# A change to a kernel

A Trainium2 kernel in raw Bass. Each change is traced through the code before it is run; then its result is given, and at the end why.

## The inputs

From the reference program:

~~~python
D_MODEL = 1024
BATCH = 1
SEQ = 256
DEPTH = 2
HEAD_DIM = 64
MIX_WIDTH = D_MODEL
N_HEADS_A = (MIX_WIDTH // 2) // (2 * HEAD_DIM)
DV_A = 2 * HEAD_DIM
N_HEADS_B = (MIX_WIDTH // 2) // HEAD_DIM
DILATED_PATTERNS = ((128, 1), (512, 4), (2048, 16))
N_HEADS_C = (MIX_WIDTH // 2) // HEAD_DIM
MOBA_BLOCK = 256
MOBA_TOPK = 3
MOBA_Q_CHUNK = 16
N_HEADS_D = (MIX_WIDTH // 2) // HEAD_DIM
FORGET_BIAS_INIT = 4.0
Q_BLOCK = 128
NUM_BUCKETS = 32
MAX_DISTANCE = 128
N_BIAS_HEADS = max(N_HEADS_A + N_HEADS_B, N_HEADS_C)
D_FF = -(-8 * D_MODEL // (3 * 256)) * 256
LN_EPS = 1e-5
DEEPNORM_ALPHA = (2 * DEPTH) ** 0.25
DEEPNORM_BETA = (8 * DEPTH) ** -0.25
ATTN_SCALE = HEAD_DIM ** -0.5
AB_SIZES = [N_HEADS_A * 2 * HEAD_DIM, N_HEADS_A * 2 * HEAD_DIM, N_HEADS_A * DV_A,
            N_HEADS_B * HEAD_DIM, N_HEADS_B * HEAD_DIM, N_HEADS_B * HEAD_DIM]
CD_SIZES = [N_HEADS_C * HEAD_DIM] * 3 + [N_HEADS_D * HEAD_DIM] * 3 + [N_HEADS_D]
IN_AB = sum(AB_SIZES)
def setup_inputs(seed=0):
    out = dict(first_inputs(seed))
    for name, value in second_inputs(seed + 1).items():
        if name != "x":
            out[name + "_2"] = value
    return out
def setup_inputs(seed=0):
    import zlib
    import numpy as np
    out = dict(_drawn_inputs(seed))
    spreads = {}
    factors = {'b_ada': 2.987,
     'diff_subln_g': 8.0,
     'forget_b': 24.696,
     'ssd_conv_b_2': 3.359,
     's5_a_re_2': 64.0,
     's5_b_re_2': 2.892,
     's5_b_im_2': 2.887,
     's5_c_re_2': 2.883,
     's5_c_im_2': 2.886,
     's5_b_glu_2': 8.0,
     'attn_q_norm_2': 8.0,
     'attn_k_norm_2': 8.0,
     'attn_rel_bias_2': 8.0,
     'pool_scale_2': 3.12}
    for name, (base, spread) in spreads.items():
        noise = np.random.default_rng([zlib.crc32(name.encode()), seed]).standard_normal(out[name].shape)
        drawn = base * np.exp(spread * noise) if base else spread * noise
        out[name] = jnp.asarray(drawn.astype(out[name].dtype))
    for name, factor in factors.items():
        out[name] = (out[name] * factor).astype(out[name].dtype)
    return out
~~~

## The kernel

This version passes the check below. Parts that the changes do not touch are left out, as marked.

~~~python
from contextlib import ExitStack
import numpy as np
import concourse.bass as bass
from concourse import mybir
F32 = mybir.dt.float32
F32R = mybir.dt.float32r
BF16 = mybir.dt.bfloat16
ACT = mybir.ActivationFunctionType
ALU = mybir.AluOpType
AX = mybir.AxisListType
P = 128
T = 256
TT = T // P
D = 1024
KC = D // P
# ... lines 16 to 30 left out
START, _n = {}, 0
for _name, _count in _PHASES:
    START[_name] = _n
    _n += _count
UNITS = _n
# ... lines 36 to 41 stand in the diff
    0, 16, 32, 48, 56, 88, 92, 96, 100, 104, 105, 106)
NCOL = 107
# ... lines 44 to 58 left out
    add = np.stack([causal] * 4 + [dilated] * 8 + [causal] * 8).astype(np.float32)
# ... lines 60 to 65 left out
def build_program(nc, a, out):
    ctx = ExitStack()
    with ctx:
        def sb(name, shape, dt=F32):
            return ctx.enter_context(nc.sbuf_tensor("s_" + name, shape, dt))
        def sem(name):
            return ctx.enter_context(nc.semaphore(name))
        bank = [ctx.enter_context(nc.psum_tensor(f"bank{i}", [P, 512], F32)) for i in range(8)]
# ... lines 74 to 78 left out
        hH = sb("hH", [P, KC, T], F32R)
        hL = sb("hL", [P, KC, T], F32R)
        mix = sb("mix", [P, 10368])
# ... lines 82 to 84 left out
        ident = sb("ident", [P, P])
        ones = sb("ones", [P, P])
        zeros = sb("zeros", [P, 640], BF16)
        cols = sb("cols", [P, NCOL])
        colC = sb("colC", [P, 48])
        adaC = sb("adaC", [P, 2, 32])
        flip = sb("flip", [P, P])
        lower = sb("lower", [P, P])
        upper = sb("upper", [P, P])
        silc = sb("silc", [P, KC])
        wsmall = sb("wsmall", [P, 2, KC, 8])
# ... lines 96 to 101 stand in the diff
            v = region[:, at:at + size]
# ... lines 103 to 116 left out
        lnv = carve(mix, 1024, 2, D)
# ... lines 118 to 121 left out
        raw_full = [sem(f"raw_full{i}") for i in range(RING)]
        ada_full = [sem(f"ada_full{i}") for i in range(2)]
        hi_ready, lo_ready, unit_used = sem("hi_ready"), sem("lo_ready"), sem("unit_used")
        proj_evac = sem("proj_evac")
        ada_step = [sem(f"ada_step{i}") for i in range(2)]
        ada_mm = [sem(f"ada_mm{i}") for i in range(2)]
# ... lines 128 to 134 stand in the diff
            sem(s) for s in ("s_ready", "s_max", "p_ready", "pT_ready", "pT_copied", "o_ready", "o_done"))
        var_ready, std_ready, ln_loaded, ln_used = (sem(s) for s in ("var_ready", "std_ready", "ln_loaded", "ln_used"))
        v_step, a_step, g_step, p_step = sem("v_step"), sem("a_step"), sem("g_step"), sem("p_step")
        setup_in, toep_out, toep_in, out_done = (sem(s) for s in ("setup_in", "toep_out", "toep_in", "out_done"))
        events = {}
        def ev(name):
            if name not in events:
                events[name] = sem("e_" + name)
            return events[name]
# ... lines 144 to 177 left out
        ones_col = ones[:, 0:1]
# ... lines 179 to 182 left out
        mv = carve(small, 56, 2, 2)
        std = carve(small, 60, 2)
        rstd = carve(small, 62, 2)
# ... lines 186 to 188 left out
        eps_ln = small[:, 136:137]
# ... lines 190 to 196 left out
        SET = 6144
# ... lines 198 to 200 left out
        addc = mix[0:20, SET + 640:SET + 1024]
        table = mix[0:NUM_BUCKETS, SET + 1024:SET + 1044]
        relrow = mix[0:8, SET + 1044:SET + 1301]
# ... lines 204 to 210 stand in the diff
        uT = carve(mix, 5144, 4, T)
        xsn = carve(mix, 6168, TT, 512)
        xdt = carve(mix, 7192, TT, 512)
# ... lines 214 to 236 left out
        def head_bcast(h):
            return ident[0:8, h:h + 1].to_broadcast([8, P])
        TRD, n_groups = {}, 0
# ... lines 240 to 249 stand in the diff
            pe.wait_ge(ev("dt_cum"), 1)
            for tt in range(TT):
                for i, src in enumerate((cumT, dtT)):
                    at = 16 * tt + 8 * i
# ... lines 254 to 260 left out
            for g in range(2):
                B, C = xbcT[:, 4 + g, :], xbcT[:, 6 + g, :]
                mm(bank[3 + g][:, 0:T], B[:, 0:P], C, start=True, stop=True)
                mm(bank[3 + g][:, T:T + P], B[:, P:T], C[:, P:T], start=True, stop=True).then_inc(ev("g_mm"), 1)
# ... lines 265 to 300 left out
            for o in range(4):
                if o >= 2:
                    pe.wait_ge(ev("sig_done"), o - 1)
# ... lines 304 to 310 stand in the diff
                A(xs, xs, ACT.Silu).then_inc(ev("xbc_silu"), 1)
            A(zn, zn, ACT.Silu).then_inc(ev("z_silu"), 1)
            act_e.wait_ge(ev("dtc_ready"), 1)
            act_e.wait_ge(ev("xs_tr"), 1)
            A(xsn[:, 0, :], bank[0][:], ACT.Copy)
            A(xsn[:, 1, :], bank[1][:], ACT.Copy).then_inc(ev("xsn_ready"), 1)
            act_e.wait_ge(ev("g_mm"), 2)
            A(G[:, 0, :], bank[3][:, 0:384], ACT.Copy)
            A(G[:, 1, :], bank[4][:, 0:384], ACT.Copy).then_inc(ev("g_ready"), 1)
            for h in range(8):
                act_e.wait_ge(ev("arg_done"), h + 1)
# ... lines 322 to 329 stand in the diff
            for o in range(4):
                act_e.wait_ge(ev("glu_mm"), o + 1)
                A(sig[:, o, :], bank[o % 2][:, 0:T], ACT.Sigmoid, bias=cols[:, C_GLUB + o:C_GLUB + o + 1])\
                    .then_inc(ev("sig_done"), 1)
            upper_part("o_even", 2)
            upper_part("o_even", 3)
        def even_dve(dve, step, split_py, transposed, lower_part):
            TTn, TS, STT = dve.tensor_tensor, dve.tensor_scalar, dve.scalar_tensor_tensor
# ... lines 338 to 340 left out
            STT(sp8[0], sp8[1], -1.0, sp8[1], ALU.mult, ALU.min).then_inc(ev("dt_abs"), 1)
# ... lines 342 to 398 left out
            for tt in range(TT):
                y = nat[:, tt, 0:512].rearrange("p (g d) -> p g d", g=2)
# ... lines 401 to 407 stand in the diff
                    .then_inc(ev("s5_y"), 1)
# ... lines 409 to 437 left out
        def odd_pe(pe, mm, transposed, attention):
            pe.wait_ge(proj_evac, PROJ["odd"] + 8 + EVAC0)
            for i, src in enumerate((qn, kn)):
                pe.wait_ge(ev("qk_norm"), i + 1)
                for c in range(4):
                    b = bank[2 * i + c // 2]
                    for tt in range(TT):
                        at = (c % 2) * T + tt * P
# ... lines 446 to 450 left out
            transposed("o_odd", nat, 4)
            pe.wait_ge(ev("pool_in"), 16)
            pe.wait_ge(ev("pooled"), 4)
# ... lines 454 to 460 stand in the diff
            for b in range(2):
                last = A(qT[:, 2 * b:2 * b + 2, :], bank[b][:].rearrange("p (c t) -> p c t", c=2), ACT.Copy,
# ... lines 463 to 470 stand in the diff
                         scale=cols[:, C_PSCALE + g:C_PSCALE + g + 1])
                if g % 2:
                    last.then_inc(t32_ready, 1)
            upper_part("o_odd", 2)
            upper_part("o_odd", 3)
        def odd_dve(dve, step, split_py, transposed, lower_part, attention):
            TTn, TS = dve.tensor_tensor, dve.tensor_scalar
# ... lines 478 to 496 left out
            dve.wait_ge(ev("band_mask"), 1)
# ... lines 498 to 504 stand in the diff
        pooled = [pool_s[0][:, 0, :], pool_s[1][:, 1, :], pool_s[2][:, 2, :], pool_s[0][:, 3, :]]
        def pooling(pool, step):
            pool.wait_ge(proj_evac, PROJ["odd"] + 8 + EVAC0)
            src, at = uTo, 0
# ... lines 509 to 513 left out
            for g, (w, z) in enumerate(zip(POOL_WINDOWS, pooled)):
                step(pool.tensor_scalar(z[:, 16:T], z[:, 16:T], 1.0 / w, None, ALU.mult))
                step(pool.tensor_tensor(z[:, 0:16], z[:, 0:16], poolc[:, 16 * g:16 * g + 16], ALU.mult))
                pool.tensor_tensor(z, z, uTo[:, g, :], ALU.subtract).then_inc(ev("pooled"), 1)
# ... lines 518 to 569 left out
        def _(pool):
            step = Chain(pool, g_step)
            def load(dst, src, s=setup_in):
                pool.dma_start(dst, src).then_inc(s, 16)
# ... lines 574 to 679 left out
        def _(act_e):
            step = Chain(act_e, a_step)
            A = act_e.activation
            def split(slot, n, turn):
# ... lines 684 to 686 left out
                act_e.wait_ge(unit_used, n + (USED0 - RING + 1))
                A(wH[:, slot, :], raw[:, slot, :], ACT.Copy).then_inc(hi_ready, 1)
            def split_py(n):
                split(n % RING, n, n // RING + 1)
            def ada_evac(slot, cnt, gdst=None, cdst=None, b=None):
                act_e.wait_ge(ada_mm[slot], cnt + 2)
                if gdst is not None:
                    A(gdst, bank[7][:], ACT.Copy, bias=1.0).then_inc(ada_out[slot], 1)
                else:
                    A(cdst, bank[b or (7, 3)[slot]][:, 0:4], ACT.Copy).then_inc(ada_out[slot], 1)
# ... lines 697 to 705 stand in the diff
                    with act_e.Fori(0, 2) as j:
                        it = m * 2 + j
                        for u in range(3):
                            n = n0 + u
                            act_e.wait_ge(unit_used, it * 3 + (n + USED0 + 1))
                            src = bank[4 + u][:].rearrange("p (a t) -> p a t", a=2)
                            if u == 0:
                                A(qT[:, bass.ds(it * 2, 2), :], src, ACT.Copy, scale=ATTN_SCALE).then_inc(proj_evac, 1)
                            elif u == 1:
                                A(kT[:, bass.ds(it * 2, 2), :], src, ACT.Copy).then_inc(proj_evac, 1)
                            else:
                                A(v[:, :, bass.ds(it * UC, UC)], src, ACT.Copy).then_inc(proj_evac, 1)
# ... lines 718 to 729 left out
            def attention(name):
# ... lines 731 to 747 left out
            def ffn(name, with_ada=False):
# ... lines 749 to 758 left out
                act_e.wait_ge(unit_used, n0 + USED0 + 2)
                hidden(0)
                split_py(n0 + 4)
                def body(i):
                    n = i * 3 + (n0 - 1)
                    s, turn = n0 + 2, i + ((n0 + 2) // RING + 1)
                    act_e.wait_ge(unit_used, n + (USED0 + 1))
# ... lines 766 to 770 left out
                if with_ada:
                    with act_e.Fori(0, 2) as m:
                        with act_e.Fori(0, 4) as j:
                            b = m * 4 + j
                            body(b + 1)
                            ada_evac(1, b + 6, cdst=adaC[:, 1, bass.ds(b * 4, 4)], b=7)
# ... lines 777 to 783 stand in the diff
                    src = mv[:, tt, 1:2] if scale is None else xss[:, tt:tt + 1]
                    A(std[:, tt:tt + 1], src, ACT.Sqrt, bias=eps, scale=scale or 1.0).then_inc(std_ready, 1)
            def load(dst, src):
                act_e.dma_start(dst, src).then_inc(ev("rows_in"), 16)
            act_e.dma_start(ident[:], a["k_ident"]).then_inc(ev("first_in"), 16)
# ... lines 789 to 795 left out
            for at, src in ((C_QN, a["attn_q_norm_2"]), (C_KN, a["attn_k_norm_2"])):
                load(rows[at:at + 1, 0:HD], src)
# ... lines 798 to 803 stand in the diff
            for b in range(4):
                ada_evac(b % 2, b // 2, cdst=adaC[:, 0, 4 * b:4 * b + 4])
# ... lines 806 to 812 left out
            A(small[0:8, 175:176], a8[:, 2:3], ACT.Exp).then_inc(ev("s5_dt"), 1)
            act_e.wait_ge(ev("s5_angle"), 1)
            step(A(s5c[:, 4, :], s5c[:, 7, :], ACT.Exp))
            A(s5c[:, 9, :], s5c[:, 8, :], ACT.Sin, scale=0.5).then_inc(ev("s5_sin"), 1)
            A(s5c[:, 1, :], s5c[:, 8, :], ACT.Sin).then_inc(ev("s5_sin"), 1)
            flipped("ab")
            e = 0
# ... lines 820 to 825 stand in the diff
                qkv(p, l)
                attention(p)
# ... lines 828 to 848 stand in the diff
                    act_e.wait_ge(ev("s5_tr"), 1)
                    A(RB[:, 0], bank[4][:].rearrange("p (m n) -> p m n", m=4), ACT.Copy)
# ... lines 851 to 857 stand in the diff
                    A(sp8[0], sp8[0], ACT.Ln, bias=1.0).then_inc(ev("dt_ln"), 1)
                for u in range(8):
                    n, k = START[p] + u, PROJ[p] + u
                    act_e.wait_ge(unit_used, n + USED0 + 1)
                    src = bank[4 + k % 3][:].rearrange("p (a t) -> p a t", a=2)
                    if l == 0:
                        dst = (zn[:, :, 256 * u:256 * u + 256] if u < 2 else
                               xpad[:, 2 * u - 4:2 * u - 2, 3:259] if u < 6 else uT[:, 2 * u - 12:2 * u - 10, :])
                    else:
                        dst = (qn, kn, v)[u // 2][:, :, 256 * (u % 2):256 * (u % 2) + 256] if u < 6 else \
                            uTo[:, 2 * u - 12:2 * u - 10, :]
# ... lines 869 to 881 stand in the diff
        def _(dve):
            step = Chain(dve, v_step)
            TTn, TS, STT = dve.tensor_tensor, dve.tensor_scalar, dve.scalar_tensor_tensor
            def split(slot, n):
# ... lines 886 to 888 left out
                TTn(wL[:, slot, :], raw[:, slot, :], wH[:, slot, :].bitcast(F32), ALU.subtract).then_inc(lo_ready, 1)
            def split_py(n):
                split(n % RING, n)
# ... lines 892 to 901 left out
            def lower_part(r, g):
# ... lines 903 to 910 stand in the diff
                    dve.wait_ge(tr_done, base + g + 1)
                    for c in (2 * g, 2 * g + 1):
                        src, dst = bank[4 + g][:, (c % 2) * T:(c % 2) * T + T], t32[:, c, :]
                        sc = scale(c) if scale else None
                        if offset:
                            last = TS(dst, src, sc, offset(c), ALU.mult, ALU.add)
                        elif sc is not None:
                            last = TS(dst, src, sc, None, ALU.mult)
                        else:
                            last = dve.tensor_copy(dst, src)
                    last.then_inc(t32_ready, 1)
                    if g:
                        lower_part(r, g - 1)
                lower_part(r, groups - 1)
# ... lines 925 to 935 left out
            def attention(name):
                g0, heads = HEAD0[name], HEADS[name]
                nfox = [0]
                def maxima(i):
# ... lines 940 to 955 left out
                    for tt, (lo, hi, bb) in enumerate(((0, 128, b0), (128, 384, b1))):
                        last = dve.tensor_tensor_reduce(out=sP[:, g % 3, lo:hi], in0=bank[g % 3][:, lo:hi], in1=bb,
                                                        scale=-1.0, scalar=3.0e38, op0=ALU.add, op1=ALU.min,
                                                        accum_out=mx[:, g % 3, tt:tt + 1])
                    last.then_inc(s_max, 1)
                def normalise(i):
# ... lines 962 to 968 left out
                    for tt in range(TT):
                        src, dst = bank[5 + g % 2][:, tt * dv:tt * dv + dv], nat[:, tt, oc:oc + dv]
# ... lines 971 to 983 left out
            def ffn(name, with_ada=False):
# ... lines 985 to 992 left out
                dve.wait_ge(unit_used, n0 + USED0 + 2)
                hidden(0, n0 + 4, (n0 + 4) % RING)
                def body(i):
# ... lines 996 to 999 left out
                    dve.wait_ge(unit_used, n + (USED0 + 3))
# ... lines 1001 to 1007 left out
# ... lines 1008 to 1019 stand in the diff
                    step(last)
                    step(STT(x[:, tt, :], x[:, tt, :], ALPHA, nat[:, tt, :], ALU.mult, ALU.add))
                    for h in range(2):
                        last = dve.bn_stats(stat[:, tt, 6 * h:6 * h + 6], x[:, tt, 512 * h:512 * h + 512])
                    step(last)
                    dve.bn_aggr(mv[:, tt, :], stat[:, tt, 0:12].rearrange("p (h s) -> p h s", h=2)).then_inc(var_ready, 1)
# ... lines 1026 to 1042 stand in the diff
                        if last:
                            ins.then_inc(ev("x_final"), 1)
                            continue
                        step(ins)
                    dve.tensor_tensor_reduce(out=nat[:, tt, :], in0=x[:, tt, :], in1=x[:, tt, :], scale=1.0, scalar=0.0,
                                             op0=ALU.mult, op1=ALU.add, accum_out=xss[:, tt:tt + 1]).then_inc(var_ready, 1)
                if last:
                    return
# ... lines 1051 to 1057 stand in the diff
            dve.memset(ones[:], 1.0)
            dve.memset(eps_ln, LN_EPS)
# ... lines 1060 to 1071 left out
            dve.wait_ge(setup_in, 16 * SETUP_LOADS)
            dve.wait_ge(ev("rows_in"), 16 * ROW_LOADS)
# ... lines 1074 to 1085 left out
            step(TTn(lam[0:1, 4:5], lam[0:1, 3:4], lam[0:1, 2:3], ALU.subtract))
            TS(lam[0:1, 5:6], lam[0:1, 4:5], -LAMBDA_INIT, None, ALU.add).then_inc(ev("lam_row"), 1)
# ... lines 1088 to 1093 stand in the diff
            TS(cols[:, C_QN:C_QN + 1], cols[:, C_QN:C_QN + 1], ATTN_SCALE, None, ALU.mult).then_inc(ev("cols_ready"), 1)
            ar, ai = colC[:, 0:16], colC[:, 16:32]
            co, si, fr, fi, mag, t5, dt, th, r, sh, t10, t11 = (s5c[:, n, :] for n in range(12))
# ... lines 1097 to 1119 left out
            step(TTn(th, t11, ar, ALU.mult))
# ... lines 1121 to 1131 stand in the diff
                    STT(F8[0], F8[1], -1.0, F8[1], ALU.mult, ALU.min).then_inc(ev("fd_abs"), 1)
                    dve.wait_ge(ev("fd_ln"), 1)
                    step(STT(F8[2], F8[1], 0.0, F8[0], ALU.max, ALU.add))
                    dve.tensor_tensor_scan(F8[3], ones[0:8, 0:1].to_broadcast([8, T]), F8[2], 0.0, ALU.mult, ALU.subtract)\
                        .then_inc(ev("fd_cum"), 1)
# ... lines 1137 to 1143 stand in the diff
                    dve.wait_ge(ev("fd_cols"), 1)
                    dve.tensor_copy(ccol[:, :, 0:8], bank[7][:, 0:16].rearrange("p (a h) -> p a h", a=TT))\
# ... lines 1146 to 1148 left out
                if l == 0:
# ... lines 1150 to 1156 left out
                    for tt in range(TT):
# ... lines 1158 to 1204 stand in the diff
            def unit_in(slot, n):
                pe.wait_ge(lo_ready, n + (LO0 + 1))
                return (wH[:, slot, :].rearrange("p (k c) -> p k c", k=KC), wL[:, slot, :].rearrange("p (k c) -> p k c", k=KC))
            def cols_unit(slot, n, dst):
# ... lines 1209 to 1215 left out
                last.then_inc(unit_used, 1)
            def toks_unit(slot, n, dst):
# ... lines 1218 to 1224 left out
                last.then_inc(unit_used, 1)
            def rows_unit(slot, n, H, L, k0, start, stop):
                pe.wait_ge(lo_ready, n + (LO0 + 1))
                wh, wl = (w[:, slot, :].rearrange("p (k c) -> p k c", k=2) for w in (wH, wL))
                for tt in range(TT):
                    for h in range(2):
                        for k in range(2):
                            c = slice(512 * h, 512 * h + 512)
                            ah, al = (z[:, k0 + k, tt * P:tt * P + P] for z in (H, L))
# ... lines 1234 to 1239 stand in the diff
                pe.wait_ge(ada_out[slot], cnt + 1)
                acc = ada_acc[:, slot, :]
                if gate:
                    mm(bank[7][:], ones[:], acc, start=True, stop=True).then_inc(ada_mm[slot], 1)
                else:
                    b = bank[7 if slot == 0 else 3]
# ... lines 1246 to 1260 stand in the diff
                for k in range(KC):
                    last = mm(bank[7][0:8, 0:T], wsmall[:, which, k, :], t32[:, k, :], start=(k == 0), stop=(k == KC - 1))
# ... lines 1263 to 1281 left out
            def attention(name):
# ... lines 1283 to 1358 left out
            pe.transpose(bank[0][:, 0:8], rows_c, ident[0:8, 0:8]).then_inc(ev("c_cols"), 1)
# ... lines 1360 to 1365 left out
            pe.wait_ge(setup_in, 16 * SETUP_LOADS)
            pe.wait_ge(ev("rows_in"), 16 * ROW_LOADS)
# ... lines 1368 to 1373 stand in the diff
            flipped("ab", 16)
            for l, (p, o, f) in enumerate((("ab", "o_ab", "ff0"), ("cd", "o_cd", "ff1"))):
                if l == 1:
                    transposed(p, x)
                    pe.wait_ge(t32_ready, 4 * TR["cd"] + 4)
                    narrow(0).then_inc(ev("fd_mm"), 1)
                split_ready(p)
                qkv(p, l)
                pe.wait_ge(proj_evac, PROJ[p] + 12 + EVAC0)
# ... lines 1383 to 1395 left out
                ffn(f, with_ada=(l == 0))
# ... lines 1397 to 1403 stand in the diff
                    for i, src in enumerate((BP[:, 0].rearrange("p (m j) c -> p m (j c)", m=4),
                                             BP[:, 1].rearrange("p (m j) c -> p m (j c)", m=4), Cpad[:, 0], Cpad[:, 1])):
                        for m in range(4):
# ... lines 1407 to 1413 stand in the diff
                split_ready(p)
                for u in range(8):
                    n, k = START[p] + u, PROJ[p] + u
                    pe.wait_ge(proj_evac, k + EVAC0 - 2)
# ... lines 1418 to 1424 stand in the diff
def kernel(**inputs):
# ... lines 1426 to 1437 left out
~~~

## The check

Each version is built for the chip and then run in the instruction-level simulator with its race detector on. The run must end, and the outputs must be finite and agree with the reference within bounds. A version can fail by a data race, a semaphore race, a deadlock, NaN or inf, wrong values, a read of memory that it has not written, or a refusal by the build. The simulator fills memory that was never written with NaN and refuses most reads of bytes that still belong to an earlier tile.

## Change 1, to the kernel above

~~~diff
--- before.py
+++ after.py
@@ -36,6 +36,7 @@
 PROJ = {"ab": 0, "cd": 12, "even": 24, "odd": 32}
 TR = {n: i for i, n in enumerate(["ab", "o_ab", "ff0", "cd", "o_cd", "ff1", "f1a", "even", "o_even", "f2a", "f1b",
                                   "odd", "o_odd", "f2b"])}
+SUMS = {n: i for i, n in enumerate(["o_ab", "ff0", "o_cd", "ff1", "f1a", "o_even", "f2a", "f1b", "o_odd", "f2b"])}
 FFN = {n: i for i, n in enumerate(["ff0", "ff1", "f1a", "f2a", "f1b", "f2b"])}
 LO0 = USED0 = EVAC0 = 3
 C_FF1, C_MIX, C_FF2, C_CONVB, C_CONVW, C_SSDN, C_GLUB, C_PSCALE, C_S5D, C_SUBLN, C_QN, C_KN = (
@@ -96,6 +97,9 @@
         small = sb("small", [P, 512])
         s5c = sb("s5c", [P, 12, 16])
         poolc = sb("poolc", [P, 64])
+        diag = sb("diag", [P, TT, P])
+        lnC = sb("lnC", [P, 64])
+        lnS = sb("lnS", [P, 3, 16])
         nat = t32[:].rearrange("p k t -> p (k t)").rearrange("p (a n) -> p a n", a=TT)
         def carve(region, at, *shape):
             size = int(np.prod(shape))
@@ -128,7 +132,7 @@
         ada_out = [sem(f"ada_out{i}") for i in range(2)]
         nat_ready, tr_done, t32_ready, th_ready, tl_ready = (
             sem(s) for s in ("nat_ready", "tr_done", "t32_ready", "th_ready", "tl_ready"))
-        y_ready = sem("y_ready")
+        y_first = sem("y_first")
         sil_done, act_mul, act_hi, act_lo = (sem(s) for s in ("sil_done", "act_mul", "act_hi", "act_lo"))
         flip_mm, flip_out = sem("flip_mm"), sem("flip_out")
         s_ready, s_max, p_ready, pT_ready, pT_copied, o_ready, o_done = (
@@ -204,7 +208,7 @@
         toepA = mix[0:20, SET + 1304:SET + 1688]
         toepE = mix[0:8, SET + 1688:SET + 2072]
         dt2 = mix[32:48, SET + 2072:SET + 2074]
-        SETUP_LOADS, ROW_LOADS = 16, 17
+        SETUP_LOADS, ROW_LOADS = 16, 19
         zn = carve(mix, 0, TT, 512)
         xpad = carve(mix, 1024, 8, 259)
         xbcT = carve(mix, 3096, 8, T)
@@ -240,10 +244,11 @@
         for name in TR:
             TRD[name] = n_groups
             n_groups += 2 if name in ("o_even", "o_odd") else 4
-        LN_TR = {0: TR["ff0"], 1: TR["cd"], 2: TR["ff1"]}
+        LN_TR = {0: "ff0", 1: "cd", 2: "ff1"}
         F8 = [late[0:8, 5632 + T * i:5632 + T * i + T] for i in range(4)]
         sq8 = carve(late, 5632, TT, 512)
         rows_c = mix[0:8, SET + 2080:SET + 2208]
+        rowL = mix[0:64, SET + 2208:SET + 2336]
         def even_pe(pe, mm, transposed, attention):
             u0 = PROJ["even"]
             pe.wait_ge(proj_evac, u0 + 8 + EVAC0)
@@ -304,7 +309,7 @@
                 for k in range(4):
                     last = mm(bank[o % 2][:, 0:T], wglu[:, k, o * P:o * P + P], gl[:, k, :], start=(k == 0), stop=(k == 3))
                 last.then_inc(ev("glu_mm"), 1)
-        def even_act(act_e, A, upper_part):
+        def even_act(act_e, A, transposed, upper_part):
             for k in range(4):
                 act_e.wait_ge(ev("conv_done"), k + 1)
                 xs = xbcT[:, 2 * k:2 * k + 2, :]
@@ -322,8 +327,7 @@
                 A(W[:, h % 2, :], W[:, h % 2, :], ACT.Exp).then_inc(ev("dec_done"), 1)
             act_e.wait_ge(ev("ssd_var"), 1)
             A(hstd[:, 0, 0:4], hstat[:, 0, 0:4], ACT.Sqrt, bias=eps_rms, scale=1.0 / 256).then_inc(ev("ssd_std"), 1)
-            upper_part("o_even", 0)
-            upper_part("o_even", 1)
+            transposed("o_even", lambda c: cols[:, C_SSDN + c:C_SSDN + c + 1], groups=2, direct=True)
             for m in range(4):
                 act_e.wait_ge(ev("s5_y"), m + 1)
                 A(gl[:, m, :], yT[:, m, :], ACT.Gelu_apprx_tanh).then_inc(ev("gelu_done"), 1)
@@ -401,7 +405,7 @@
                 TTn(y, y, hstd[:, 1, 2 * tt:2 * tt + 2].unsqueeze(2).to_broadcast([P, 2, 256]), ALU.mult).then_inc(nat_ready, 1)
             dve.wait_ge(nat_ready, 2 * TR["o_even"] + 2)
             dve.sem_inc(ev("ssd_done"), 1)
-            transposed("o_even", lambda c: cols[:, C_SSDN + c:C_SSDN + c + 1], groups=2)
+            transposed("o_even", lambda c: cols[:, C_SSDN + c:C_SSDN + c + 1], groups=2, direct=True)
             def s5_out(m):
                 dve.wait_ge(ev("s5_used"), 4 * m + 4)
                 STT(yT[:, m, :], uT[:, m, :], cols[:, C_S5D + m:C_S5D + m + 1], bank[2 + m % 2][:, 0:T], ALU.mult, ALU.add)\
@@ -454,7 +458,7 @@
             for g in range(4):
                 last = mm(bank[6 + g // 2][:, (g % 2) * T:(g % 2) * T + T], wpool[:, g, :], pooled[g], start=True, stop=True)
             last.then_inc(ev("pool_mm"), 1)
-        def odd_act(act_e, A, upper_part, attention):
+        def odd_act(act_e, A, transposed, upper_part, attention):
             act_e.wait_ge(ev("qk_var"), 1)
             A(hstd[:], hstat[:], ACT.Sqrt, bias=eps_rms, scale=1.0 / HD).then_inc(ev("qk_std"), 1)
             act_e.wait_ge(ev("qk_tr"), 1)
@@ -463,8 +467,7 @@
                          scale=cols[:, C_QN:C_QN + 1])
             last.then_inc(ev("q_done"), 1)
             attention("odd")
-            upper_part("o_odd", 0)
-            upper_part("o_odd", 1)
+            transposed("o_odd", groups=2, direct=True)
             act_e.wait_ge(ev("pool_mm"), 1)
             for g in range(4):
                 last = A(t32[:, 4 + g, :], bank[6 + g // 2][:, (g % 2) * T:(g % 2) * T + T], ACT.Copy,
@@ -498,7 +501,7 @@
             attention("odd")
             dve.wait_ge(o_done, HEAD0["odd"] + len(HEADS["odd"]))
             dve.sem_inc(nat_ready, 2)
-            transposed("o_odd", groups=2)
+            transposed("o_odd", groups=2, direct=True)
             for g in (2, 3):
                 lower_part(TR["o_odd"], g)
         POOL_WINDOWS = (2, 4, 8, 16)
@@ -697,9 +700,18 @@
             def upper_part(name, g):
                 act_e.wait_ge(t32_ready, 4 * TR[name] + g + 1)
                 A(hH[:, 2 * g:2 * g + 2, :], t32[:, 2 * g:2 * g + 2, :], ACT.Copy).then_inc(th_ready, 1)
-            def transposed(name):
-                for g in range(4):
-                    upper_part(name, g)
+            def transposed(name, scale=None, groups=4, direct=False):
+                for g in range(groups):
+                    if not direct:
+                        upper_part(name, g)
+                        continue
+                    act_e.wait_ge(tr_done, TRD[name] + g + 1)
+                    for c in (2 * g, 2 * g + 1):
+                        last = A(hH[:, c, :], bank[4 + g][:, (c % 2) * T:(c % 2) * T + T], ACT.Copy,
+                                 scale=scale(c) if scale else 1.0)
+                    last.then_inc(th_ready, 1)
+            def sqrt_table():
+                step(A(small[:, 139:140], eps_ln, ACT.Sqrt))
             def qkv(name, l):
                 n0, u0 = START[name], PROJ[name]
                 with act_e.Fori(0, 2) as m:
@@ -777,7 +789,7 @@
                 with act_e.Fori(9 if with_ada else 1, FC - 1) as i:
                     body(i)
                 body(FC - 1)
-                split_py(n0 + 35)
+                sqrt_table()
             def root(e, scale, eps):
                 for tt in range(TT):
                     act_e.wait_ge(var_ready, 2 * e + tt + 1)
@@ -798,6 +810,8 @@
                 load(rows[at:at + 1, HD:P], src)
             load(rowC[0:16, :], a["s5_a_re_2"][0].rearrange("(n g) p -> n (g p)", g=2))
             load(rowC[16:32, :], a["s5_a_im_2"][0].rearrange("(n g) p -> n (g p)", g=2))
+            load(rowL[0:32, :], a["ln_g"].rearrange("l n (k p) -> (l n k) p", p=P))
+            load(rowL[32:64, :], a["ln_b"].rearrange("l n (k p) -> (l n k) p", p=P))
             load(dt2, a["s5_log_dt_2"][0].rearrange("(n g) -> n g", g=2))
             act_e.wait_ge(ev("c_cols"), 1)
             A(silc[:], bank[0][:, 0:8], ACT.Silu).then_inc(ev("silc"), 1)
@@ -820,6 +834,7 @@
             for l, (p, o, f) in enumerate((("ab", "o_ab", "ff0"), ("cd", "o_cd", "ff1"))):
                 if l == 1:
                     transposed(p)
+                    split_py(START[p] + 2)
                     act_e.wait_ge(ev("fd_abs"), 1)
                     step(A(F8[0], F8[0], ACT.Exp))
                     A(F8[0], F8[0], ACT.Ln, bias=1.0).then_inc(ev("fd_ln"), 1)
@@ -828,21 +843,25 @@
                 if l == 0:
                     act_e.wait_ge(ev("sub_var"), 1)
                     A(hstd[:, 0, 0:8], hstat[:, 0, 0:8], ACT.Sqrt, bias=eps_ln, scale=1.0 / P).then_inc(ev("sub_std"), 1)
-                transposed(o)
-                for u in range(4):
+                transposed(o, (lambda c: cols[:, C_SUBLN:C_SUBLN + 1] if c < 4 else 1.0) if l == 0 else None, direct=True)
+                sqrt_table()
+                for u in range(3):
                     split_py(START[o] + u + RING)
                 if l == 0:
                     flipped("cd")
                 root(e, None, eps_ln)
                 transposed(f)
+                split_py(START[f] + 2)
                 ffn(f, with_ada=(l == 0))
                 root(e + 1, None, eps_ln)
                 e += 2
             for l, (f1, p, o, f2) in enumerate((("f1a", "even", "o_even", "f2a"), ("f1b", "odd", "o_odd", "f2b"))):
                 if l == 1:
                     flipped("odd")
+                gain = lambda at, l=l: (lambda c: cols[:, at + 8 * l + c:at + 8 * l + c + 1])
                 root(e, 1.0 / D, eps_rms)
-                transposed(f1)
+                transposed(f1, gain(C_FF1), direct=True)
+                split_py(START[f1] + 2)
                 ffn(f1)
                 root(e + 1, 1.0 / D, eps_rms)
                 if l == 0:
@@ -851,7 +870,8 @@
                     A(RB[:, 1], bank[5][:].rearrange("p (m n) -> p m n", m=4), ACT.Copy)
                     A(CT[:, 0], bank[6][:].rearrange("p (m n) -> p m n", m=4), ACT.Copy)
                     A(CT[:, 1], bank[7][:].rearrange("p (m n) -> p m n", m=4), ACT.Copy, scale=-1.0).then_inc(ev("s5_bc"), 1)
-                transposed(p)
+                transposed(p, gain(C_MIX), direct=(l == 1))
+                split_py(START[p] + 2)
                 if l == 0:
                     act_e.wait_ge(ev("dt_abs"), 1)
                     step(A(sp8[0], sp8[0], ACT.Exp))
@@ -869,13 +889,15 @@
                     A(dst, src, ACT.Copy).then_inc(proj_evac, 1)
                     split_py(n + RING)
                 if l == 0:
-                    even_act(act_e, A, upper_part)
+                    even_act(act_e, A, transposed, upper_part)
                 else:
-                    odd_act(act_e, A, upper_part, attention)
-                for u in range(4):
+                    odd_act(act_e, A, transposed, upper_part, attention)
+                sqrt_table()
+                for u in range(3):
                     split_py(START[o] + u + RING)
                 root(e + 2, 1.0 / D, eps_rms)
-                transposed(f2)
+                transposed(f2, gain(C_FF2), direct=True)
+                split_py(START[f2] + 2)
                 ffn(f2)
                 e += 3
         @block.vector
@@ -903,8 +925,19 @@
                 dve.wait_ge(th_ready, 4 * r + g + 1)
                 TTn(hL[:, 2 * g:2 * g + 2, :], t32[:, 2 * g:2 * g + 2, :], hH[:, 2 * g:2 * g + 2, :].bitcast(F32),
                     ALU.subtract).then_inc(tl_ready, 1)
-            def transposed(name, scale=None, offset=None, whole=True, groups=4):
+            def transposed(name, scale=None, offset=None, whole=True, groups=4, direct=False):
                 r, base = TR[name], TRD[name]
+                if direct:
+                    for g in range(groups):
+                        dve.wait_ge(th_ready, 4 * r + g + 1)
+                        for c in (2 * g, 2 * g + 1):
+                            src, upper_c = bank[4 + g][:, (c % 2) * T:(c % 2) * T + T], hH[:, c, :].bitcast(F32)
+                            if scale:
+                                last = STT(hL[:, c, :], src, scale(c), upper_c, ALU.mult, ALU.subtract)
+                            else:
+                                last = TTn(hL[:, c, :], src, upper_c, ALU.subtract)
+                        last.then_inc(tl_ready, 1)
+                    return
                 if whole:
                     dve.wait_ge(tr_done, base + groups)
                 for g in range(groups):
@@ -1008,12 +1041,14 @@
                 with dve.Fori(9 if with_ada else 1, FC - 1) as i:
                     body(i)
                 body(FC - 1)
-                split_py(n0 + 35)
-            def used_all(name, count):
-                dve.wait_ge(unit_used, START[name] + count + USED0)
-            def layer_norm(e, gate):
-                dve.wait_ge(ln_loaded, 32 * (e + 1))
+            def y_in(tt, name):
+                if tt == 0:
+                    dve.wait_ge(y_first, SUMS[name] + 1)
+                else:
+                    dve.wait_ge(unit_used, START[name] + (33 if name in FFN else 4) + USED0)
+            def layer_norm(e, gate, y):
                 for tt in range(TT):
+                    y_in(tt, y)
                     for h in range(2):
                         last = TTn(nat[:, tt, 512 * h:512 * h + 512], bank[2 * tt + h][:],
                                    gate1[:, gate, 512 * h:512 * h + 512], ALU.mult)
@@ -1026,17 +1061,27 @@
                 for tt in range(TT):
                     dve.wait_ge(std_ready, 2 * e + tt + 1)
                     step(dve.reciprocal(rstd[:, tt:tt + 1], std[:, tt:tt + 1]))
-                    step(TS(x[:, tt, :], x[:, tt, :], mv[:, tt, 0:1], rstd[:, tt:tt + 1], ALU.subtract, ALU.mult))
-                    step(TTn(x[:, tt, :], x[:, tt, :], lnv[:, 0, :], ALU.mult))
-                    TTn(x[:, tt, :], x[:, tt, :], lnv[:, 1, :], ALU.add).then_inc(nat_ready if e < 3 else ev("x_one"), 1)
-                if e < 3:
-                    dve.wait_ge(nat_ready, 2 * LN_TR[e] + 2)
+                    TS(x[:, tt, :], x[:, tt, :], mv[:, tt, 0:1], rstd[:, tt:tt + 1], ALU.subtract, ALU.mult)\
+                        .then_inc(nat_ready if e < 3 else ev("x_norm"), 1)
+                if e == 3:
+                    affine(e)
+            def affine(e):
+                dve.wait_ge(ln_loaded, 32 * (e + 1))
+                if e == 3:
+                    dve.wait_ge(ev("x_norm"), 2)
                 else:
-                    dve.wait_ge(ev("x_one"), 2)
+                    dve.wait_ge(tr_done, TRD[LN_TR[e]] + 4)
+                for tt in range(TT):
+                    TTn(x[:, tt, :], x[:, tt, :], lnv[:, 0, :], ALU.mult).then_inc(ev("x_gain"), 1)
+                for tt in range(TT):
+                    dve.wait_ge(ev("x_gain"), 2 * e + tt + 1)
+                    TTn(x[:, tt, :], x[:, tt, :], lnv[:, 1, :], ALU.add).then_inc(ev("x_done"), 1)
+                dve.wait_ge(ev("x_done"), 2 * e + 2)
                 dve.sem_inc(ln_used, 1)
-            def rms(e, add=None, last=False):
+            def rms(e, add=None, y=None, last=False):
                 for tt in range(TT):
                     if add is not None:
+                        y_in(tt, y)
                         for h in range(2):
                             xs = x[:, tt, 512 * h:512 * h + 512]
                             ins = STT(xs, bank[2 * tt + h][:], add, xs, ALU.mult, ALU.add)
@@ -1051,7 +1096,7 @@
                 for tt in range(TT):
                     dve.wait_ge(std_ready, 2 * e + tt + 1)
                     step(dve.reciprocal(rstd[:, tt:tt + 1], std[:, tt:tt + 1]))
-                    TS(nat[:, tt, :], x[:, tt, :], rstd[:, tt:tt + 1], None, ALU.mult).then_inc(nat_ready, 1)
+                    TS(diag[:, tt, :], ident[:], rstd[:, tt:tt + 1], None, ALU.mult).then_inc(nat_ready, 1)
             for s, k in ((lo_ready, LO0), (unit_used, USED0), (proj_evac, EVAC0), (nat_ready, 2), (ada_mm[0], 1),
                          (ada_mm[1], 1), (ada_out[0], 1), (ada_out[1], 1)):
                 dve.sem_inc(s, k)
@@ -1088,6 +1133,7 @@
             dve.wait_ge(ev("lam_col"), 1)
             dve.tensor_copy(neg_lam, bank[2][:, 256:257])
             dve.wait_ge(ev("cols_tr"), 1)
+            dve.tensor_copy(lnC[:], bank[2][:, 176:240])
             dve.tensor_copy(colC[:], bank[2][:, 128:176]).then_inc(ev("cols_ready"), 1)
             step(dve.tensor_copy(cols[:], bank[2][:, 0:NCOL]))
             TS(cols[:, C_SUBLN:C_SUBLN + 1], cols[:, C_SUBLN:C_SUBLN + 1], 1.0 - LAMBDA_INIT, None, ALU.mult)
@@ -1121,11 +1167,21 @@
             step(TTn(r, t10, ai, ALU.mult))
             step(TTn(th, th, r, ALU.subtract))
             step(TTn(fi, th, t5, ALU.mult))
+            def join(e, l, at):
+                sh, sc = adaC[:, l, at:at + 8], adaC[:, l, at + 8:at + 16]
+                step(TS(sc, sc, 1.0, None, ALU.add))
+                step(TTn(lnS[:, e, 0:8], lnC[:, 8 * e:8 * e + 8], sc, ALU.mult))
+                step(TTn(lnS[:, e, 8:16], lnC[:, 32 + 8 * e:40 + 8 * e], sc, ALU.mult))
+                step(TTn(lnS[:, e, 8:16], lnS[:, e, 8:16], sh, ALU.add))
+            def normed(e):
+                name = LN_TR[e]
+                transposed(name, lambda c: lnS[:, e, c:c + 1], lambda c: lnS[:, e, 8 + c:9 + c], whole=False)
+                split_py(START[name] + 2)
+                affine(e)
             e = 0
             for l, (p, o, f) in enumerate((("ab", "o_ab", "ff0"), ("cd", "o_cd", "ff1"))):
-                col = lambda at, l=l: (lambda c: adaC[:, l, at + c:at + c + 1])
                 if l == 1:
-                    transposed(p, col(8), col(0), whole=False)
+                    normed(1)
                 if l == 1:
                     dve.wait_ge(ev("fd_mm"), 1)
                     step(TS(F8[1], bank[7][0:8, 0:T], a8[:, 0:1], -1.0, ALU.add, ALU.mult))
@@ -1137,7 +1193,7 @@
                 qkv(p, l)
                 if l == 0:
                     dve.wait_ge(ada_out[1], 7)
-                    step(TS(adaC[:, 0, 24:32], adaC[:, 0, 24:32], 1.0, None, ALU.add))
+                    join(0, 0, 16)
                     dve.wait_ge(flip_out, FLIP0["ab"] + 6)
                 else:
                     dve.wait_ge(flip_out, FLIP0["cd"] + 4)
@@ -1158,47 +1214,43 @@
                         v4 = nat[:, tt, 0:512].rearrange("p (h d) -> p h d", d=P)
                         TTn(v4, v4, hstd[:, 1, 4 * tt:4 * tt + 4].unsqueeze(2).to_broadcast([P, 4, P]), ALU.mult)\
                             .then_inc(nat_ready, 1)
-                    transposed(o, lambda c: cols[:, C_SUBLN:C_SUBLN + 1] if c < 4 else ones_col)
+                    transposed(o, lambda c: cols[:, C_SUBLN:C_SUBLN + 1] if c < 4 else ones_col, direct=True)
                 else:
                     dve.wait_ge(o_done, HEAD0[p] + len(HEADS[p]))
                     dve.sem_inc(nat_ready, 2)
-                    transposed(o)
-                for u in range(4):
+                    transposed(o, direct=True)
+                for u in range(3):
                     split_py(START[o] + u + RING)
-                used_all(o, 4)
-                layer_norm(e, 0)
-                transposed(f, col(24), col(16), whole=False)
+                layer_norm(e, 0, o)
+                normed(e)
                 ffn(f, with_ada=(l == 0))
-                used_all(f, 33)
-                layer_norm(e + 1, 1)
-                e += 2
                 if l == 0:
                     dve.wait_ge(ada_out[1], 15)
-                    TS(adaC[:, 1, 8:16], adaC[:, 1, 8:16], 1.0, None, ALU.add)
-                    step(TS(adaC[:, 1, 24:32], adaC[:, 1, 24:32], 1.0, None, ALU.add))
-            add = None
+                    join(1, 1, 0)
+                    join(2, 1, 16)
+                layer_norm(e + 1, 1, f)
+                e += 2
             for l, (f1, p, o, f2) in enumerate((("f1a", "even", "o_even", "f2a"), ("f1b", "odd", "o_odd", "f2b"))):
                 gain = lambda at, l=l: (lambda c: cols[:, at + 8 * l + c:at + 8 * l + c + 1])
-                rms(e, add)
-                transposed(f1, gain(C_FF1))
+                rms(e, 0.5 if l else None, "f2a")
+                transposed(f1, gain(C_FF1), direct=True)
+                split_py(START[f1] + 2)
                 ffn(f1)
-                used_all(f1, 33)
-                rms(e + 1, 0.5)
-                transposed(p, gain(C_MIX))
+                rms(e + 1, 0.5, f1)
+                transposed(p, gain(C_MIX), direct=(l == 1), whole=False)
+                split_py(START[p] + 2)
                 if l == 0:
                     even_dve(dve, step, split_py, transposed, lower_part)
                 else:
                     odd_dve(dve, step, split_py, transposed, lower_part, attention)
-                for u in range(4):
+                for u in range(3):
                     split_py(START[o] + u + RING)
-                used_all(o, 4)
-                rms(e + 2, 1.0)
-                transposed(f2, gain(C_FF2))
+                rms(e + 2, 1.0, o)
+                transposed(f2, gain(C_FF2), direct=True)
+                split_py(START[f2] + 2)
                 ffn(f2)
-                used_all(f2, 33)
-                add = 0.5
                 e += 3
-            rms(e, 0.5, last=True)
+            rms(e, 0.5, "f2b", last=True)
         @block.tensor
         def _(pe):
             mm = pe.matmul
@@ -1234,6 +1286,8 @@
                             for i, (s, w) in enumerate(((ah, wh), (ah, wl), (al, wh))):
                                 last = mm(bank[2 * tt + h][:], s, w[:, k, c], start=(start and k == 0 and i == 0),
                                           stop=(stop and k == 1 and i == 2), skip_group_check=True)
+                    if stop and tt == 0:
+                        last.then_inc(y_first, 1)
                 last.then_inc(unit_used, 1)
             def ada(l, slot, cnt, gate):
                 pe.wait_ge(ada_step[slot], cnt * 8 + 8)
@@ -1246,15 +1300,18 @@
                     for u in range(4):
                         last = mm(b[:, u:u + 1], acc[:, u * P:u * P + P], ones_col, start=True, stop=True)
                     last.then_inc(ada_mm[slot], 1)
-            def transposed(name, src, chunks=KC):
-                pe.wait_ge(nat_ready, 2 * TR[name] + 2)
-                for g in range(chunks // 2):
-                    for c in range(2):
-                        for tt in range(TT):
-                            k = 2 * g + c
-                            last = pe.transpose(bank[4 + g][:, c * T + tt * P:c * T + tt * P + P],
-                                                src[:, tt, k * P:k * P + P], ident[:])
-                    last.then_inc(tr_done, 1)
+            def transposed(name, src, chunks=KC, scaled=False):
+                for tt in range(TT):
+                    pe.wait_ge(nat_ready, 2 * TR[name] + tt + 1)
+                    for k in range(chunks):
+                        at = (k % 2) * T + tt * P
+                        dst, piece = bank[4 + k // 2][:, at:at + P], src[:, tt, k * P:k * P + P]
+                        if scaled:
+                            last = mm(dst, piece, diag[:, tt, :], start=True, stop=True)
+                        else:
+                            last = pe.transpose(dst, piece, ident[:])
+                        if tt and k % 2:
+                            last.then_inc(tr_done, 1)
             def split_ready(name):
                 pe.wait_ge(tl_ready, 4 * TR[name] + 4)
             def narrow(which):
@@ -1368,6 +1425,7 @@
             mm(bank[1][0:20, 0:TOEP], table, onehot, start=True, stop=True).then_inc(ev("toep_mm"), 1)
             pe.wait_ge(ev("dt_rows"), 1)
             pe.transpose(bank[2][:, 0:NCOL], rows, ident[0:NCOL, 0:NCOL])
+            pe.transpose(bank[2][:, 176:240], rowL, ident[0:64, 0:64])
             pe.transpose(bank[2][:, 128:176], rowC, ident[0:48, 0:48]).then_inc(ev("cols_tr"), 1)
             pe.wait_ge(ev("lam_row"), 1)
             mm(bank[2][:, 256:257], ones[0:1, :], lam[0:1, 5:6], start=True, stop=True).then_inc(ev("lam_col"), 1)
@@ -1397,7 +1455,7 @@
             for l, (f1, p, o, f2) in enumerate((("f1a", "even", "o_even", "f2a"), ("f1b", "odd", "o_odd", "f2b"))):
                 if l == 1:
                     flipped("odd", 48)
-                transposed(f1, nat)
+                transposed(f1, x, scaled=True)
                 ffn(f1)
                 if l == 0:
                     pe.wait_ge(ev("bp_ready"), 1)
@@ -1407,7 +1465,7 @@
                             last = pe.transpose(bank[4 + i][:, m * P:m * P + P], src[:, m, :], ident[:])
                     last.then_inc(ev("s5_tr"), 1)
                     pe.wait_ge(ev("s5_bc"), 1)
-                transposed(p, nat)
+                transposed(p, x, scaled=True)
                 if l == 0:
                     pe.wait_ge(t32_ready, 4 * TR["even"] + 4)
                     narrow(1).then_inc(ev("dt_mm"), 1)
@@ -1418,7 +1476,7 @@
                     (toks_unit if u < (2, 6)[l] else cols_unit)(n % RING, n, bank[4 + k % 3])
                 (even_pe if l == 0 else odd_pe)(pe, mm, transposed, attention)
                 out_proj(o)
-                transposed(f2, nat)
+                transposed(f2, x, scaled=True)
                 ffn(f2)
     return nc
 _SHAPE = (1, T, D)
~~~

### Trace

1. Hunks in order:
 - `SUMS` gives ten sum phases an index. New SBUF tensors are `diag` (1 KiB per partition), `lnC` (256 B) and `lnS` (192 B).
 - Semaphore `y_ready` becomes `y_first`. `ROW_LOADS` goes from 17 to 19. `LN_TR` now holds names. `rowL` sits at mix columns SET+2208 to SET+2336.
 - `even_act` and `odd_act` take `transposed` and use `direct=True` with two groups.
 - ACT `transposed` gains a direct path (tr_done, banks 4 to 7, hH, th_ready). `sqrt_table` is added.
 - `split_py(n0 + 35)` moves from the end of `ffn` to after the next transposition, as `split_py(START[..] + 2)`. The out-projection loops run 3 splits instead of 4.
 - DVE `transposed` gains a direct path (th_ready, banks 4 to 7, hL, tl_ready).
 - `used_all` becomes `y_in`. `layer_norm` is split from `affine`. `rms` writes `diag` instead of scaled `nat`.
 - `join` and `normed` fold the LN gain and bias into `lnS`.
 - PE: `rows_unit` increments y_first; `transposed` runs tt outermost and may multiply by `diag`; one transpose of `rowL` goes to bank 2.

2. Row loads. The two added `load(rowL[...])` calls raise rows_in by 32, and 17 + 2 = 19 matches. Each fills 32 rows of 128, so all of `rowL` is written. PE transposes it to bank 2 columns 176 to 239, between 128:176 and column 256, before the `cols_tr` increment. DVE copies `lnC` after `wait_ge(ev("cols_tr"), 1)`. The other names in the hidden part of the setup region cannot be checked against 2208 to 2336. Nothing printed collides.

3. Does the moved split keep unit order? An FFN has 33 units, so n0+35 equals START[next]+2. After an out projection of 4 units, the old last split was START[o]+3+RING; it must equal START[f]+2 = START[o]+6, which gives RING = 3. Both engines move the split to the same place, and the slot wait needs only the preceding phase's last unit. The numbering stays consecutive.

4. y_first. `if stop and tt == 0` increments once per summed phase, after the tt=0 half has gone into banks 0 and 1. DVE then reads banks 0 and 1 while PE writes banks 2 and 3. The SUMS order o_ab, ff0, o_cd, ff1, f1a, o_even, f2a, f1b, o_odd, f2b is program order, and tt=1 waits for unit_used. The banks are disjoint, which the Trainium skill's PSUM page allows.

5. PE transposition. With 8 chunks, tr_done rises at tt=1, k = 1, 3, 5, 7: four times, as TRD expects; with 4 chunks, twice. The scaled form computes piece.T @ diag, which scales token columns by rstd. This is the intended result.

6. LN split. `affine(1)` now runs after the cd transposition. Could ACT's qkv evacuation overwrite `lnv` inside `mix`? ACT first waits for `fd_abs`, which DVE increments only after `normed(1)` and its `x_done` wait. `x` itself is rewritten only after `tr_done` reaches TRD+4. That ordering holds.

7. Direct path data. ACT reads bank 4+g after tr_done and writes hH; DVE reads the same bank only after th_ready, so the two readers do not meet in one bank. `STT(hL, src, scale, upper_c, mult, subtract)` has one PSUM tensor input, as the skill's VectorE rule requires.

8. Direct path semaphores. The ordinary DVE path, for each g, writes t32 and ends with `last.then_inc(t32_ready, 1)`, four per full transposition. The new branch ends each g with `last.then_inc(tl_ready, 1)` and then executes `return`, so it never reaches that increment. ACT's direct path increments only th_ready. Does any wait still count t32_ready over all phases? `upper_part` does: `act_e.wait_ge(t32_ready, 4 * TR[name] + g + 1)`, with `TR` unchanged.

9. The numbers. TR gives ab 0, o_ab 1, ff0 2.
 - In the passing kernel, o_ab waits for 5 to 8 and ff0 for 9 to 12. The phase ab must therefore supply 4 and o_ab another 4; a surplus would let o_ab's upper part read t32 early.
 - After the change, o_ab is direct on both engines: ACT `transposed(o, ..., direct=True)`, DVE `transposed(o, ..., direct=True)`. t32_ready stays at 4, while th_ready and tl_ready reach 8.
 - For ff0, ACT calls `transposed(f)` without direct, so g=0 waits for t32_ready >= 4*2+0+1 = 9.
 - DVE in `normed(0)` takes the ordinary path. g=0 copies the bank and raises t32_ready to 5; g=1 raises it to 6. It then calls `lower_part(r, 0)`, which waits for th_ready >= 4*2+0+1 = 9.
 - th_ready is 8, and its next increment comes from the ACT instruction behind the wait for 9.

10. Can anything else raise t32_ready in between? The start-up `sem_inc` list covers lo_ready, unit_used, proj_evac, nat_ready, ada_mm and ada_out, not t32_ready. The other printed increment is in `odd_act`, far later and on the blocked ACT queue. Even if DVE issued all four ff0 groups, the total would be 8, still below 9. The left-out lines are the same in both versions, and step 9 accounts for their share as ab's 4. PE then stands at the FFN's split wait, tl_ready for ff0, so it cannot help either.

11. Later phases carry the same shortfall: cd has `pe.wait_ge(t32_ready, 4 * TR["cd"] + 4)` = 16, and even needs 4*7+4 = 32, with o_cd and f1a direct as well. They are never reached.

12. Weighing. The split order, y_first, the LN folding and the bank accesses close on printed lines. The missing t32_ready increments leave ACT at 9 and DVE at th_ready 9 in the first ff0 transposition, on every schedule and independent of data. The forecast is that the run stops there with ACT and DVE waiting on each other, before any output is stored.

Verdict before the run: it deadlocks (chance of passing: 4 in 100).

### Result

The version deadlocked.

~~~text
DeadlockException: Deadlock detected!
simulate(): machine quiescent with 53 timeline(s) still parked — deadlock:
  core 0 I-1183: parked on SemWait { wait: SyncWait { sync_type: semaphore, id: 117, ant_name: Some("t32_ready"), wait_mode: sem_ge_imm, wait_value: Some(9), wait_reg: None }, receive_overhead_ns: 8 }
  core 0 I-2744: parked on SemWait { wait: SyncWait { sync_type: semaphore, id: 118, ant_name: Some("th_ready"), wait_mode: sem_ge_imm, wait_value: Some(9), wait_reg: None }, receive_overhead_ns: 7 }
[cut]
~~~

## Trying a fix

Steps 8 to 10 found this fault. The first message line is ACT's `upper_part` for ff0, parked on t32_ready >= 9; the second is DVE's `lower_part`, parked on th_ready >= 9. The rest is cut. The fix lets the direct path supply t32_ready; incrementing on ACT also keeps o_odd's later increments in queue order.

~~~diff
--- before.py
+++ after.py
@@ -711,4 +711,5 @@
                                  scale=scale(c) if scale else 1.0)
                     last.then_inc(th_ready, 1)
+                    act_e.sem_inc(t32_ready, 1)
             def sqrt_table():
                 step(A(small[:, 139:140], eps_ln, ACT.Sqrt))
~~~

Each direct group now raises t32_ready once, so ff0 starts from 8, cd's wait for 16 and even's for 32 are met, and o_even and o_odd get 2 before their own groups. The increment follows tr_done on ACT and precedes the next phase's producers, so the counts stay ordered. Risks are faults hidden behind the first deadlock, in the later direct phases, the split order or the setup region; they weigh moderately. Chance of passing: 70 in 100.

The patched version passed the check.

The run confirms that one `act_e.sem_inc(t32_ready, 1)` per direct group satisfies every wait on `t32_ready`, and that nothing else fails the check; the patched version was not run on a chip. The patch cures the fault and keeps the whole change. The added increments mark groups that write no `t32`, so they only keep the index arithmetic valid. The waits in `upper_part` and PE's two were the other place to mend.

## Why change 1 failed

A wait whose value is a phase index times a fixed count holds only while each earlier phase supplies that count, whether or not it writes the buffer. Before the change, each group of DVE's ordinary path ended with `last.then_inc(t32_ready, 1)`, which protected these waits.

The rule comes from the code's arithmetic. A chip would hang too (not run): the Trainium skill's page on debugging hangs lists unsatisfiable semaphore waits as a cause.

The trace in hindsight. The forecast was right, by the real cause. Steps 8 and 9 decided it.

Recounted, these hold: 4*3+4 = 16 for `cd`, 4*7+4 = 32 for `even`, RING = 3, and `t32_ready` at most 8 with all four `ff0` groups.

Step 10's place for PE, "the FFN's split wait", rested on left-out lines, as did step 9's share for `ab`; step 2 could not check `rowL` against the left-out names of the setup region. The patched version keeps the `rowL` layout, the moved splits and the old wait values, so its pass bears out the layout, the splits and a share for `ab` large enough for those waits, for the simulator only. PE's place is not shown by the printed message.

To carry over. When some phases take a new path that skips a semaphore's increment, recompute every wait on that semaphore whose value is a phase index times a fixed count, on each engine that waits.
